# A change to a kernel

A Trainium2 kernel in raw Bass. Each change is traced through the code before it is run; then its result is given, and at the end why.

## The inputs

From the reference program:

~~~python
D_MODEL = 1024
BATCH = 1
SEQ = 1024
DEPTH = 2
GRID_W = 64
CTX_LEN = 256
HEAD_DIM = 64
N_FREQ = HEAD_DIM // 4
RET_HEADS = 4
SWA_Q_HEADS = 8
SWA_KV_HEADS = 2
GDN_HEADS = 4
RET_W = RET_HEADS * HEAD_DIM
SWA_W = SWA_Q_HEADS * HEAD_DIM
SWA_KV_W = SWA_KV_HEADS * HEAD_DIM
GDN_W = GDN_HEADS * HEAD_DIM
MIX_W = RET_W + SWA_W + GDN_W
IN_W = 4 * RET_W + SWA_W + 2 * SWA_KV_W + 4 * GDN_W + 4 * GDN_HEADS
WINDOW = 128
Q_BLOCK = 128
RET_CHUNK = 64
GDN_CHUNK = 64
CONV_W = 3
D_FF = ((8 * D_MODEL + 3 * 256 - 1) // (3 * 256)) * 256
ROPE_BASE = 10000.0
EPS = 1e-6
NEG_INF = -1e30
N_MOD = 6
kernel_name = 'hybrid_parallel_heads_dit_block'
_drawn_inputs = setup_inputs
def setup_inputs(seed: int = 0) -> dict:
    key = jax.random.key(seed)
    ks = jax.random.split(key, 20)
    def nrm(k, shape, scale):
        return jax.random.normal(k, shape, jnp.float32) * scale
    dt = jnp.exp(jax.random.uniform(ks[15], (DEPTH, 2, GDN_HEADS), jnp.float32,
                                    minval=np.log(1e-3), maxval=np.log(1e-1)))
    return {
        'x': nrm(ks[0], (BATCH, SEQ, D_MODEL), 1.0),
        'c': nrm(ks[1], (BATCH, D_MODEL), 1.0),
        'ctx': nrm(ks[2], (BATCH, CTX_LEN, D_MODEL), 1.0),
        'c_ctx': nrm(ks[3], (D_MODEL,), 1.0),
        'ada_w': nrm(ks[4], (DEPTH, D_MODEL, N_MOD * D_MODEL), 0.5 * D_MODEL ** -0.5),
        'ada_b': nrm(ks[5], (DEPTH, N_MOD * D_MODEL), 0.02),
        'norm_mix_w': 1.0 + nrm(ks[6], (DEPTH, D_MODEL), 0.02),
        'norm_ffn_w': 1.0 + nrm(ks[7], (DEPTH, D_MODEL), 0.02),
        'w_in': nrm(ks[8], (DEPTH, D_MODEL, IN_W), D_MODEL ** -0.5),
        'ret_rate': 5.0 + jnp.arange(RET_HEADS, dtype=jnp.float32) + nrm(ks[9], (DEPTH, 2, RET_HEADS), 0.1),
        'ret_norm_w': 1.0 + nrm(ks[10], (DEPTH, RET_W), 0.02),
        'swa_sinks': nrm(ks[11], (DEPTH, SWA_Q_HEADS), 1.0),
        'gdn_conv_w': nrm(ks[12], (DEPTH, CONV_W, 3 * GDN_W), CONV_W ** -0.5),
        'gdn_a_log': jnp.log(jax.random.uniform(ks[13], (DEPTH, 2, GDN_HEADS), jnp.float32,
                                                minval=1.0, maxval=16.0)),
        'gdn_dt_bias': dt + jnp.log(-jnp.expm1(-dt)),
        'gdn_norm_w': 1.0 + nrm(ks[14], (DEPTH, HEAD_DIM), 0.02),
        'w_out': nrm(ks[16], (DEPTH, MIX_W, D_MODEL), MIX_W ** -0.5),
        'w_ffn_in': nrm(ks[17], (DEPTH, D_MODEL, 2 * D_FF), D_MODEL ** -0.5),
        'w_ffn_out': nrm(ks[18], (DEPTH, D_FF, D_MODEL), D_FF ** -0.5),
        'final_norm_w': 1.0 + nrm(ks[19], (D_MODEL,), 0.02),
    }
def setup_inputs(seed=0):
    import zlib
    import numpy as np
    out = dict(_drawn_inputs(seed))
    spreads = {}
    factors = {'norm_mix_w': 7.427,
     'norm_ffn_w': 6.519,
     'ret_norm_w': 8.0,
     'swa_sinks': 8.0,
     'gdn_norm_w': 8.0,
     'final_norm_w': 2.833}
    for name, (base, spread) in spreads.items():
        noise = np.random.default_rng([zlib.crc32(name.encode()), seed]).standard_normal(out[name].shape)
        drawn = base * np.exp(spread * noise) if base else spread * noise
        out[name] = __import__('jax').numpy.asarray(drawn.astype(out[name].dtype))
    for name, factor in factors.items():
        out[name] = (out[name] * factor).astype(out[name].dtype)
    return out
~~~

## The kernel

This version passes the check below. Parts that the changes do not touch are left out, as marked.

~~~python
from contextlib import ExitStack
import numpy as np
import concourse.bass as bass
from concourse import mybir
ALU = mybir.AluOpType
ACT = mybir.ActivationFunctionType
AX = mybir.AxisListType
F32 = mybir.dt.float32
F32R = mybir.dt.float32r
P = 128
DM = 1024
KC = DM // P
CTX, LAT = 256, 1024
TOK = CTX + LAT
TILES = TOK // P
DEPTH = 2
HD = 64
RH, SH, GH = 4, 8, 4
# ... lines 19 to 35 left out
class Stage:
# ... lines 37 to 43 left out
    def ps(self, name, shape, dt=F32):
        return self.mem.enter_context(self.nc.psum_tensor(f"{self.name}_{name}", shape, dt))
# ... lines 46 to 66 left out
def modulating(nc, st, parts, cs, ada_w, ada_b, norms, ident, mods):
# ... lines 68 to 76 left out
    acc = [st.ps(f"m_acc{u}", [2, 512]) for u in range(2)]
    cols = st.ps("m_cols", [P, NM * 2])
# ... lines 79 to 95 left out
    def scalar(act):
        act.wait_ge(small_in, 16 + 32 * len(parts))
        act.activation(c_s[:], c_in[:], ACT.Silu).then_inc(silu_done, 1)
        with act.Fori(0, TURNS) as g:
            for u in range(2):
                act.wait_ge(acc_done[u], g + 1)
                act.activation(rows[:, bass.ds(g * 1024 + u * 512, 512)], acc[u][:], ACT.Copy).then_inc(row_done[u], 1)
        act.wait_ge(turned, 1)
        act.activation(product[:].rearrange("p m v -> p (m v)"), cols[:], ACT.Copy).then_inc(cols_out, 1)
# ... lines 105 to 118 left out
    def gpsimd(pool):
        pool.wait_ge(small_in, 16 + 32 * len(parts))
        pool.wait_ge(cols_out, 1)
        for i, (layer, first, n) in enumerate(parts):
            mod, amix, affn = mods[layer]
            here = slice(starts[i] * KC, (starts[i] + n) * KC)
            pool.tensor_tensor(mod[:, first * KC:(first + n) * KC, :], product[:, here, :],
                               bias[:, here].unsqueeze(2).broadcast_to([P, n * KC, 2]), ALU.add).then_inc(mod_done, 1)
# ... lines 127 to 130 left out
            pool.tensor_tensor(out[:], out[:], nw[:, i, :].unsqueeze(2).broadcast_to([P, KC, 2]), ALU.mult).then_inc(scale_done, 1)
        pool.wait_ge(scale_done, len(parts))
    return sync, scalar, tensor, gpsimd
def normed(nc, st, x, scale, mod, shift0, lo, hi_t, lo_t, ones, eps, bufs=None, ms=None):
    slices = token_slices(lo)
    if bufs is None:
        bufs = ([st.sb(f"sq{u}", [P, 512])[:] for u in range(2)], [st.sb(f"scaled{u}", [P, 512])[:] for u in range(2)],
                [st.sb(f"inv{s}", [P, n])[:] for s, (t0, n) in enumerate(slices)])
        ms = [st.ps(f"ms{s}", [P, 512]) for s in range(len(slices))]
# ... lines 140 to 143 left out
        for s, (t0, n) in enumerate(slices):
# ... lines 145 to 149 left out
        for s, (t0, n) in enumerate(slices):
# ... lines 151 to 154 left out
        for s, (t0, n) in enumerate(slices):
# ... lines 156 to 161 left out
        for s, (t0, n) in enumerate(slices):
# ... lines 163 to 165 left out
    def dve_norm(dve):
        def scale_one(i):
# ... lines 168 to 176 left out
            dve.scalar_tensor_tensor(scaled[i % 2][:, 0:n], x[:, k, t0:t0 + n], scale[:, k, v:v + 1], inv[s],
# ... lines 178 to 190 left out
def project(nc, layer, x, w_in, proj, mod, amix, ones, eps):
    with Stage(nc, f"prj{layer}") as st:
# ... lines 193 to 199 left out
        acc = [st.ps(f"acc{b}", [P, 512]) for b in range(5)]
# ... lines 201 to 206 left out
        with nc.Block() as block:
# ... lines 208 to 213 left out
            def split_hi(act, g):
                for k in range(KC):
# ... lines 216 to 220 left out
                    act.activation(w_hi[:, k, :], raw[:, k, :], ACT.Copy).then_inc(w_rounded, 1)
# ... lines 222 to 226 left out
            def _(act):
                act_norm(act, between=lambda act: split_hi(act, 0))
                def copy(g, t):
                    act.wait_ge(summed, g * TILES + t + 1)
                    act.wait_ge(stored[t % 5], (g * 2 + t // 5) * 16)
                    act.activation(out[:, t % 5, :], acc[t % 5][:, 0:GW], ACT.Copy).then_inc(copied[t % 5], 1)
                with act.Fori(0, GROUPS - 1) as g:
                    for t in range(0, TILES, 2):
                        copy(g, t)
                    split_hi(act, g + 1)
                for t in range(0, TILES, 2):
                    copy(GROUPS - 1, t)
            @block.vector
            def _(dve):
                split_lo(dve, 0)
                dve_norm(dve)
                def copy(g, t):
                    dve.wait_ge(summed, g * TILES + t + 1)
                    dve.wait_ge(stored[t % 5], (g * 2 + t // 5) * 16)
                    dve.tensor_copy(out[:, t % 5, :], acc[t % 5][:, 0:GW]).then_inc(copied[t % 5], 1)
                with dve.Fori(0, GROUPS - 1) as g:
                    for t in range(1, TILES - 1, 2):
                        copy(g, t)
                    split_lo(dve, g + 1)
                    copy(g, TILES - 1)
                for t in range(1, TILES, 2):
                    copy(GROUPS - 1, t)
# ... lines 254 to 280 left out
class WeightUnits:
# ... lines 282 to 295 left out
    def round(self, act, u, n):
        act.wait_ge(self.landed[u], n * 16 + 16)
        act.wait_ge(self.used[u], n + u)
        act.activation(self.hi[u][:], self.raw[u][:], ACT.Copy).then_inc(self.rounded[u], 1)
# ... lines 300 to 303 left out
    mm = pe.matmul(out, w_hi, b_hi, start=first, stop=False)
# ... lines 305 to 308 left out
def ffn(nc, layer, x, lo, units, mod, affn, ones, eps):
# ... lines 310 to 315 left out
    with Stage(nc, f"ffn{layer}") as st:
# ... lines 317 to 322 left out
        bank = [[st.ps(f"bank{i}{s}", [P, 512]) for s in range(len(slices))] for i in range(2)]
# ... lines 324 to 343 left out
        def act_up(act, j, c, n, b, before):
# ... lines 345 to 350 left out
            for s, (t0, ln) in enumerate(slices):
                act.wait_ge(free[1][s], b + 1)
                act.activation(a_hi[:, j, t0:t0 + ln], prod[:, t0:t0 + ln], ACT.Copy).then_inc(a_rounded, 1)
# ... lines 354 to 449 left out
C_ID, C_LE, C_GE, C_GT, C_LT, C_C0, C_C1, C_DIST = range(8)
def constants():
    l, i = np.arange(P)[:, None], np.arange(P)[None, :]
    same = (l // 64) == (i // 64)
    mats = [l == i, same & (l <= i), same & (l >= i), same & (l > i), same & (l < i),
            (l < 64) & (i >= 0), (l >= 64) & (i >= 0)]
    mats = [m.astype(np.float32) for m in mats] + [(i - l).astype(np.float32)]
    mats = np.stack(mats, 1)
# ... lines 458 to 460 left out
    qsteps = np.broadcast_to(np.stack([np.arange(P) + 1.0, P - np.arange(P) + 0.0]), (P, 2, P)).astype(np.float32)
# ... lines 462 to 470 left out
    return mats, tri, ksteps, qsteps, rope
# ... lines 472 to 475 left out
def prepare(nc, layer, proj, rope, conv_w, small, mats, tri, ksteps, qsteps, pack, feat, diag, tot, swq, swk):
    with Stage(nc, f"pre{layer}") as st:
        dual = lambda n, shape: [st.sb(f"{n}{u}", shape) for u in range(2)]
        pr = dual("pr", [P, IN_W])
        before, after = dual("before", [P, 768]), dual("after", [P, 768])
# ... lines 481 to 506 left out
        b_r, b_q, b_k, b_g, b_d, b_s, b_D, b_h = [st.ps(f"b_{n}", [P, 512]) for n in "rqkgdsDh"]
# ... lines 508 to 513 left out
        mat = lambda m: mats[:, m, :]
# ... lines 515 to 517 left out
        def per_head(ap8):
            return heads(ap8, 2).unsqueeze(3).broadcast_to(B4)
        def over_dirs(ap256):
            return heads(ap256, 4).unsqueeze(1).broadcast_to(B4)
# ... lines 522 to 531 left out
        with nc.Block() as block:
            @block.sync
            def _(sp):
# ... lines 535 to 565 left out
                for t0, t1 in ((0, 2), (2, TILES)):
                    sp.dma_start(ab[:, t0:t1, :], proj[row_of(t0):row_of(t0) + (t1 - t0) * P, G_A:IN_W].rearrange("(t p) n -> p t n", p=P)).then_inc(s["in_gates"], 16)
# ... lines 568 to 584 left out
            def _(act):
# ... lines 586 to 588 left out
                act.activation(lg[:], rate, ACT.Exp, scale=-float(np.log(2.0))).then_inc(s["lnready"], 1)
                act.wait_ge(s["lnready"], 1)
                act.activation(lg[:], lg[:], ACT.Ln, scale=-1.0, bias=one[:]).then_inc(s["lgn"], 1)
# ... lines 592 to 594 left out
                act.activation(be[:], bm[:], ACT.Exp, scale=-1.0).then_inc(s["be"], 1)
# ... lines 596 to 600 left out
                def tile(n, u, t):
# ... lines 602 to 608 left out
                    act.activation(es[:], b_s[:, 0:32], ACT.Exp).then_inc(s["es"], 1)
# ... lines 610 to 616 left out
                    act.activation(pk[u][:, T_RV:T_RV + 256], pr[u][:, R_V:R_V + 256], ACT.Copy).then_inc(s["rv"], 1)
# ... lines 618 to 620 left out
                    act.activation(sqT[:].rearrange("p a n -> p (a n)"), b_q[:], ACT.Copy, scale=0.125).then_inc(s["sqT"], 1)
                    got(s["turned_k"]); act.wait_ge(s["o_swk"], t * 16)
                    act.activation(skT[:], b_k[:, 0:P], ACT.Copy).then_inc(s["skT"], 1)
                    got(s["turned_r"]); act.wait_ge(o_feat[u], n * 32)
                    act.activation(ft[u][:, F_RQ:F_RQ + 4, :].rearrange("p a n -> p (a n)"), b_r[:], ACT.Copy).then_inc(s["ftr"], 1)
                    got(s["turned_g"]); spent(s["prod_e"], s["prod_o"])
                    act.activation(khT[:].rearrange("p a n -> p (a n)"), b_g[:, 0:256], ACT.Copy).then_inc(s["khT"], 1)
                    act.activation(qhT[:].rearrange("p a n -> p (a n)"), b_g[:, 256:512], ACT.Copy).then_inc(s["qhT"], 1)
                    got(s["turned_d"])
                    act.activation(ft[u][:, F_D:F_N, :].rearrange("p (d a) n -> p d a n", d=2)[:, :, F_GQD:F_GQD + 2, :],
                                   b_d[:].rearrange("p (d a n) -> p d a n", d=2, a=2), ACT.Copy).then_inc(s["ftd"], 1)
                tiles(act, tile)
            @block.gpsimd
            def _(pool):
# ... lines 635 to 648 left out
                def swap(n, u, t):
                    pool.wait_ge(in_main[u], n * 48 + 48); spent(t, s["rotated"])
                    for base, hs, at in ((R_Q, 8, 0), (S_Q, 10, 512)):
                        src = pr[u][:, base:base + hs * 64].rearrange("p (h a u f) -> p h a u f", h=hs, a=2, u=2)
                        dst = swp[:, at:at + hs * 64].rearrange("p (h a u f) -> p h a u f", h=hs, a=2, u=2)
                        for half in range(2):
                            for axis in range(2):
                                sn = rp[u][:, 1, 32 * axis + 16 * half:32 * axis + 16 * half + 16].unsqueeze(1).broadcast_to([P, hs, 16])
                                pool.tensor_tensor(dst[:, :, axis, half, :], src[:, :, axis, 1 - half, :], sn, ALU.mult).then_inc(s["swapped"], 1)
                def tile(n, u, t, last):
# ... lines 659 to 661 left out
                    pool.tensor_tensor(mb[:], tri[:].unsqueeze(2).broadcast_to(B4), per_head(of_tile(beta, t)), ALU.mult).then_inc(s["mb"], 1)
# ... lines 663 to 677 left out
            def _(dve):
                over_tiles = lambda ap8: ap8.unsqueeze(1).broadcast_to([P, TILES, 8])
# ... lines 680 to 688 left out
                dve.tensor_tensor(kd[:], heads(lg[:], 2), ksteps[:].unsqueeze(2).broadcast_to([P, 2, RH]), ALU.mult).then_inc(s["expo"], 1)
# ... lines 690 to 706 left out
                def tile(n, u, t):
# ... lines 708 to 715 left out
                    dve.tensor_tensor(gu[:], tri[:].unsqueeze(2).broadcast_to(B4), per_head(of_tile(g, t)), ALU.mult).then_inc(s["gu"], 1)
                    dve.wait_ge(s["turned_r"], t); dve.wait_ge(s["turned_q"], t); dve.wait_ge(s["turned_k"], t)
                    spent(s["rk"])
                    cos = lambda n: rp[u][:, 0, :].unsqueeze(1).broadcast_to([P, n, 64])
# ... lines 720 to 733 left out
                    dve.tensor_tensor(packed(u, T_RK, 512), over_dirs(hot[:, 256:512]), kd[:].unsqueeze(3).broadcast_to(B4), ALU.mult).then_inc(s["rk"], 1)
# ... lines 735 to 739 left out
                    dve.tensor_tensor(heads(kh[:], 4), heads(cv[:, 256:512], 4), rn[:, 4:8].unsqueeze(2).broadcast_to([P, 4, 64]), ALU.mult).then_inc(s["kh"], 1)
                    spent(s["qg"])
                    dve.scalar_tensor_tensor(heads(qh[:], 4), heads(cv[:, 0:256], 4), 0.125, rn[:, 0:4].unsqueeze(2).broadcast_to([P, 4, 64]),
# ... lines 743 to 751 left out
                    for d, col, q in ((0, F_D + F_RQD, s["ftf"]), (1, F_D + F_DN + F_RQD, s["ftb"])):
                        dve.tensor_tensor(ft[u][:, col:col + 2, :], b_r[:, 0:256].rearrange("p (a n) -> p a n", a=2), qd[:, d, :, :], ALU.mult).then_inc(q, 1)
# ... lines 754 to 764 left out
            def _(pe):
                def tile(n, u, t):
# ... lines 767 to 773 left out
                    for m, c0_, c1_, gcol in ((C_LE, 0, 4, 0), (C_GE, 4, 8, 4), (C_GT, 8, 12, 0), (C_LT, 12, 16, 4),
                                              (C_C0, 16, 24, 0), (C_C1, 24, 32, 0)):
                        mm = pe.matmul(b_s[:, c0_:c1_], mat(m), of_tile(g, t)[:, gcol:gcol + c1_ - c0_], start=True, stop=True)
# ... lines 777 to 782 left out
                    for c in range(4):
                        mm = pe.transpose(b_r[:, c * P:(c + 1) * P], hot[:, c * P:(c + 1) * P], mat(C_ID))
                    mm.then_inc(s["turned_r"], 1)
                    spent(s["sqT"])
                    for c in range(4):
                        mm = pe.transpose(b_q[:, c * P:(c + 1) * P], hp[:, c * P:(c + 1) * P], mat(C_ID))
                    mm.then_inc(s["turned_q"], 1)
                    spent(s["lt"], s["at"])
                    pe.transpose(b_k[:, 0:P], hot[:, 1024:1152], mat(C_ID)).then_inc(s["turned_k"], 1)
                    got(s["kh"], s["qh"]); spent(s["khT"], s["qhT"])
                    for c in range(4):
                        src = (kh, qh)[c // 2]
                        mm = pe.transpose(b_g[:, c * P:(c + 1) * P], src[:, (c % 2) * P:(c % 2 + 1) * P], mat(C_ID))
                    mm.then_inc(s["turned_g"], 1)
                    got(s["qg"]); spent(s["ftd"])
                    for c in range(4):
                        mm = pe.transpose(b_d[:, c * P:(c + 1) * P], qg[:, c // 2, 2 * (c % 2):2 * (c % 2) + 2, :], mat(C_ID))
# ... lines 800 to 802 left out
                    for odd, bank, q in ((0, b_h, s["prod_e"]), (1, b_k, s["prod_o"])):
                        for pair in range(2):
                            for c in range(2):
                                d, j = slice(64 * odd, 64 * odd + 64), slice(64 * c, 64 * c + 64)
                                for o, rhs in ((0, khT), (128, qhT)):
                                    at = 256 * odd + o + 64 * pair
                                    mm = pe.matmul(bank[j, at:at + 64], khT[d, pair, j], rhs[d, pair, j], start=True, stop=True)
                        mm.then_inc(q, 1)
                tiles(pe, tile)
def solve(nc, layer, diag, inv, beside):
    NB = 2 * TILES * GH
    with Stage(nc, f"slv{layer}") as st:
# ... lines 815 to 825 left out
        with nc.Block() as block:
# ... lines 827 to 835 left out
            def _(act):
                for d in range(2):
                    act.wait_ge(landed[d], 32)
                    act.activation(neg[d][:], n_in[d][:], ACT.Copy, scale=-1.0).then_inc(negated[d], 1)
# ... lines 840 to 846 left out
            def substitute(eng, d):
                eng.wait_ge(unit[d], 1)
                eng.wait_ge(negated[d], 1)
                for step in range(31):
# ... lines 851 to 855 left out
                    row = xt[d][:, :, cols, r].unsqueeze(3).broadcast_to([NB, 2, n_c, n_a])
                    n_col = neg[d][:, :, r, after].unsqueeze(2).broadcast_to([NB, 2, n_c, n_a])
# ... lines 858 to 879 left out
def join(nc, layer, pack, inv, feat, us):
    with Stage(nc, f"jn{layer}") as st:
        off = [st.sb(f"off{u}", [P, 8, P]) for u in range(2)]
        both = [st.sb(f"both{u}", [P, 16, P]) for u in range(2)]
# ... lines 884 to 886 left out
        u_o = [st.sb(f"u{d}", [P, 2, 2, HD]) for d in range(2)]
        w_o = [st.sb(f"w{d}", [P, 2, P]) for d in range(2)]
        b_y, b_g, b_u, b_w = [[st.ps(f"b_{n}{d}", [P, 512]) for d in range(2)] for n in "yguw"]
# ... lines 890 to 894 left out
        with nc.Block() as block:
# ... lines 896 to 920 left out
            def _(pe):
                with pe.Fori(0, TILES // 2) as n:
                    for u in range(2):
                        t = n * 2 + u
                        pe.wait_ge(landed[u], n * NL + NL)
                        for d in range(2):
                            pe.wait_ge(y_out[d], t)
                            for h in range(4):
                                mm = pe.matmul(b_y[d][:, h * P:(h + 1) * P], off[u][:, 4 * d + h, :], both[u][:, 4 * h + 2 + d, :], start=True, stop=True)
# ... lines 930 to 936 left out
                        for d in range(2):
# ... lines 938 to 945 left out
                            for h in range(4):
                                pair = slice(512 + 128 * (h // 2), 512 + 128 * (h // 2) + 128)
                                mm = pe.matmul(b_u[d][:, h * P:(h + 1) * P], xt[d][:, h, :], vn[u][:, pair], start=True, stop=True)
                            mm.then_inc(u_sum[d], 1)
            @block.scalar
            def _(act):
                with act.Fori(0, TILES // 2) as n:
                    for u in range(2):
                        t = n * 2 + u
                        for d in range(2):
                            act.wait_ge(y_sum[d], t + 1)
                            act.wait_ge(g_sum[d], t)
                            act.activation(y[d][:].rearrange("p h n -> p (h n)"), b_y[d][:], ACT.Copy).then_inc(y_out[d], 1)
                        for d in range(2):
                            act.wait_ge(w_sum[d], t + 1)
                            act.wait_ge(stored[d], t * 32)
                            act.activation(w_o[d][:].rearrange("p a n -> p (a n)"), b_w[d][:, 0:256], ACT.Copy).then_inc(w_out[d], 1)
# ... lines 963 to 995 left out
def scan(nc, layer, pack, feat, tot, us, small, mats, o_ret, o_gdn):
    with Stage(nc, f"scn{layer}") as st:
# ... lines 998 to 1005 left out
        S, Sg = st.sb("S", [P, 2, 2, P]), st.sb("Sg", [P, 2, 2, P])
# ... lines 1007 to 1012 left out
        b_z, b_o, b_S, b_k, b_r, b_R = [st.ps(f"b_{n}", [P, 512]) for n in ("z", "o", "S", "k", "r", "R")]
        s = signals(st, """set_in const zeroed rate_e lgs cds cdhs gths fars keeps egs masked1 mask_done
            in0 in1 z_sum z_done dS_sum Sg_done S_done o_sum o_out k_sum scored r_sum r_out dR_sum Rg_done R_done
# ... lines 1016 to 1019 left out
        dist = mats[:, C_DIST, :]
# ... lines 1021 to 1027 left out
        with nc.Block() as block:
# ... lines 1029 to 1061 left out
            def _(pool):
# ... lines 1063 to 1067 left out
                def body(n, u, t, tb):
                    for c in range(2):
                        pool.wait_ge(s["S_done"], t * 4 + 2 * c)
                        for d, tt, cc in ((0, t, c), (1, tb, 1 - c)):
                            g = gth[:, bass.ds(tt, 1), cc, d, :].rearrange("p a n -> p (a n)").unsqueeze(2).broadcast_to([P, 2, P])
                            pool.tensor_tensor(Sg[:, d], S[:, d], g, ALU.mult).then_inc(s["Sg_done"], 1)
                        if c == 0:
                            pool.wait_ge(s["R_done"], t * 2)
                            pool.tensor_tensor(Rg[:], R[:], cdh[:].unsqueeze(3).broadcast_to([P, 2, 2, P]), ALU.mult).then_inc(s["Rg_done"], 1)
                tile_pairs(pool, body)
            @block.scalar
            def _(act):
                act.wait_ge(s["set_in"], 32)
                act.wait_ge(s["const"], 1)
                act.activation(lg[:], sm[:, 2, :], ACT.Exp, scale=-float(np.log(2.0))).then_inc(s["rate_e"], 1)
                act.wait_ge(s["rate_e"], 1)
                act.activation(lg[:], lg[:], ACT.Ln, scale=-1.0, bias=one[:]).then_inc(s["lgs"], 1)
                act.wait_ge(s["lgs"], 1)
                act.activation(cd[:].rearrange("p d a q -> p (d a q)"), lg[:], ACT.Exp, scale=float(P)).then_inc(s["cds"], 1)
                act.wait_ge(s["fars"], 2)
                for h in range(4):
                    if h:
                        act.wait_ge(s["masked1"], h)
                    for d in range(2):
                        act.activation(eg[:, d, :], far[:, d, :], ACT.Exp, scale=lg[:, 4 * d + h:4 * d + h + 1]).then_inc(s["egs"], 1)
                def body(n, u, t, tb):
                    for c in range(2):
                        act.wait_ge(s["o_sum"], t * 2 + c + 1)
                        for d, tt, cc in ((0, t, c), (1, tb, 1 - c)):
                            act.activation(o_gdn[:, d, :, bass.ds(tt * P + 64 * cc, 64)],
                                           b_o[:, 0:256].rearrange("p (a n) -> p a n", a=2)[:, :, half(d)], ACT.Copy).then_inc(s["o_out"], 1)
                        if c == 0:
                            act.wait_ge(s["r_sum"], t + 1)
                            for d, tt in ((0, t), (1, tb)):
                                act.activation(o_ret[:, d, :, bass.ds(tt * P, P)],
                                               b_r[:, 256 * d:256 * d + 256].rearrange("p (a n) -> p a n", a=2), ACT.Copy,
                                               scale=0.125).then_inc(s["r_out"], 1)
# ... lines 1105 to 1153 left out
            def _(pe):
                pe.wait_ge(s["zeroed"], 8)
                def body(n, u, t, tb):
                    pe.wait_ge(in_s[u], n * NL + NL)
                    for c in range(2):
# ... lines 1159 to 1192 left out
                                h = 2 * a + p
                                mm = pe.matmul(b_o[half(p), a * P:(a + 1) * P], z[:, h * 64:h * 64 + 64],
                                               kaz[c][u][:, :, T_AT + h * 64:T_AT + h * 64 + 64], start=False, stop=(a == 1))
                        mm.then_inc(s["o_sum"], 1)
                        if c == 0:
                            pe.wait_ge(s["r_out"], t * 2)
                            pe.wait_ge(s["R_done"], t * 2)
                            for d in range(2):
                                for a in range(2):
                                    at = 256 * d + 128 * a
                                    pe.matmul(b_r[:, at:at + P], R[:, d, a, :], fd[u][:, d, F_RQD + a, :], start=(d == 0 and a == 0), stop=False)
                            pe.wait_ge(s["scored"], t + 1)
                            for a in range(2):
                                for p in range(2):
                                    h = 2 * a + p
                                    mm = pe.matmul(b_r[half(p), a * P:(a + 1) * P], rkv[u][:, 0, 256 + h * 64:256 + h * 64 + 64], scores[:, h, :], start=False, stop=(a == 1))
                            mm.then_inc(s["r_sum"], 1)
                tile_pairs(pe, body)
def window(nc, layer, t0, proj, swq, swk, sinks, mats, ys_hi, ys_lo):
    NT = TILES - t0
    G = NT * SH
    with Stage(nc, f"win{layer}") as st:
        k_raw, k_hi = [[st.sb(f"{n}{u}", [P, TOK], dt) for u in range(2)] for n, dt in (("k_raw", F32), ("k_hi", F32R))]
        k_lo = [st.sb(f"k_lo{u}", [HD, TOK], F32R) for u in range(2)]
        values = st.sb("values", [P, TILES, P])
        sink, nsink = st.sb("sink", [P, SH]), st.sb("nsink", [P, SH])
        ident, edge = st.sb("ident", [P, P], F32R), st.sb("edge", [P, 2, P], F32R)
        q_raw = [[st.sb(f"q_raw{i}{u}", [P, 4, P]) for u in range(2)] for i in range(2)]
        q_two = [[st.sb(f"q_two{i}{u}", [P, 4, P], F32R) for u in range(2)] for i in range(2)]
        top, nmax = [[st.sb(f"{n}{i}", [P, SH]) for i in range(2)] for n in ("top", "nmax")]
        part, shifted, esink, den, rden = [[st.sb(f"{n}{i}", [P, SH]) for i in range(2)] for n in ("part", "shifted", "esink", "den", "rden")]
        prob = [st.sb(f"prob{i}", [P, 5 * P]) for i in range(2)]
        probT = [st.sb(f"probT{i}", [P, 5, P]) for i in range(4)]
# ... lines 1226 to 1232 stand in the diff
        q_in = [st.sem(f"q_in{i}") for i in range(2)]
        def blocks(T):
            t = T + t0
            local = [] if t < 2 else [b for b in (t - 1, t, t + 1) if 2 <= b < TILES]
            return local, local + [0, 1]
        def head(g):
            T, i = g // SH, g % SH
            return T, i % 2, i // 2, (i % 2) * 4 + i // 2
        def split(T):
            n = len(blocks(T)[1])
            return (n + 1) // 2, n
        with nc.Block() as block:
            @block.sync
            def _(sp):
                def queries(T):
                    for u in range(2):
                        for half in range(2):
                            sp.dma_start(q_raw[T % 2][u][64 * half:64 * half + 64], swq[T + t0, 64 * u:64 * u + 64]).then_inc(q_in[T % 2], 16)
                for u in range(2):
                    for half in range(2):
                        sp.dma_start(k_raw[u][64 * half:64 * half + 64, :], swk[64 * u:64 * u + 64, P:P + TOK]).then_inc(k_in[u], 16)
                    if u == 0:
                        queries(0)
                sp.dma_start(sink[:], sinks[layer]).then_inc(s["set_in"], 16)
                sp.dma_start(values[:, 0:2, :], proj[R0 + 1:R0 + 1 + CTX, S_V:S_V + P].rearrange("(b p) n -> p b n", p=P)).then_inc(s["set_in"], 16)
                sp.dma_start(values[:, 2:TILES, :], proj[row_of(2):row_of(2) + LAT, S_V:S_V + P].rearrange("(b p) n -> p b n", p=P)).then_inc(s["set_in"], 16)
                queries(1)
                for T in range(2, NT):
                    sp.wait_ge(s["q_split"], 2 * (T - 1))
                    queries(T)
            @block.gpsimd
            def _(pool):
                def queries(T):
                    i = T % 2
                    pool.wait_ge(q_in[i], (T // 2 + 1) * 64)
                    if T >= 2:
                        pool.wait_ge(s["s_sum"], (T - 1) * SH)
# ... lines 1270 to 1278 left out
                for T in range(NT):
                    pool.wait_ge(s["y_rounded"], T + 1)
                    pool.wait_ge(s["q_split"], 2 * min(T + 2, NT))
                    tok = slice((T + t0) * P, (T + t0 + 1) * P)
                    pool.tensor_tensor(ys_lo[:, :, tok], yf[T % 2][:].rearrange("p (c n) -> p c n", c=4), ys_hi[:, :, tok].bitcast(F32),
                                       ALU.subtract).then_inc(s["y_split"], 1)
                    if T + 2 < NT:
                        queries(T + 2)
            @block.tensor
            def _(pe):
                def scores(g):
# ... lines 1290 to 1294 left out
                        pe.wait_ge(s["k_split"], g + 1)
                    if g % SH < 2:
                        pe.wait_ge(s["q_split"], 2 * T + u + 1)
                    if g >= 2:
                        pe.wait_ge(s["e_done"], g - 1)
                    q, out = q_two[T % 2][u][:, c, :], b_s[g % 2]
                    n = len(local) * P
                    if n:
                        k0 = local[0] * P
                        pe.matmul(out[:, 512 - n:512], q, k_hi[u][:, k0:k0 + n], start=True, stop=False)
                        pe.matmul(out[:, 512 - n:512], q_two[T % 2][u][0:HD, c, :], k_lo[u][:, k0:k0 + n], start=False, stop=False)
                        if len(local) == 3:
                            both = out[:, 128:512].rearrange("p (b n) -> p b n", b=3)[:, 0::2, :]
                            pe.matmul(both, ident[:], edge[:], start=False, stop=True)
                        elif local[0] == T + t0:
                            pe.matmul(out[:, 384:512], ident[:], edge[:, 1, :], start=False, stop=True)
                        else:
                            pe.matmul(out[:, 256:384], ident[:], edge[:, 0, :], start=False, stop=True)
                    pe.matmul(out[:, 512:512 + CTX], q, k_hi[u][:, 0:CTX], start=True, stop=False)
                    pe.matmul(out[:, 512:512 + CTX], q_two[T % 2][u][0:HD, c, :], k_lo[u][:, 0:CTX], start=False, stop=True).then_inc(s["s_sum"], 1)
                def turn(g):
                    n0, n = split(head(g)[0])
                    pe.wait_ge(s["e_done"], g + 1)
                    if g:
                        pe.wait_ge(s["t0_out"], g)
                        pe.wait_ge(s["t1_out"], g)
                    for b in range(n):
                        bank = b_t0[:, b * P:(b + 1) * P] if b < n0 else b_t1[:, (b - n0) * P:(b - n0 + 1) * P]
                        mm = pe.transpose(bank, prob[g % 2][:, b * P:(b + 1) * P], mats[:, C_ID, :])
                    mm.then_inc(s["t_sum"], 1)
                def attend(pair):
                    T, _, c, _ = head(2 * pair)
                    keys = blocks(T)[1]
                    if pair == 0:
# ... lines 1329 to 1350 stand in the diff
                scores(1)
                for g in range(G):
                    turn(g)
                    if g + 2 < G:
                        scores(g + 2)
                    if g % 2 == 0 and g:
                        attend(g // 2 - 1)
                    if g % SH == 1 and g > SH:
                        spread(g // SH - 1)
                attend(G // 2 - 1)
                spread(NT - 1)
            @block.vector
            def _(dve):
                dve.wait_ge(s["set_in"], 48)
                dve.tensor_scalar(nsink[:], sink[:], -1.0, None, ALU.mult).then_inc(s["ready"], 1)
                dve.tensor_scalar(edge[:, 0, :], mats[:, C_DIST, :], 0.0, NEG, ALU.is_lt, ALU.mult).then_inc(s["ready"], 1)
                dve.tensor_scalar(edge[:, 1, :], mats[:, C_DIST, :], 0.0, NEG, ALU.is_gt, ALU.mult)
                for u in range(2):
                    dve.wait_ge(s["k_rounded"], u + 1)
                    dve.tensor_tensor(k_lo[u][:], k_raw[u][0:HD, :], k_hi[u][0:HD, :].bitcast(F32), ALU.subtract).then_inc(s["k_split"], 1)
                def maximum(g):
                    T, u, c, h = head(g)
                    n = len(blocks(T)[0]) * P
                    i = T % 2
                    dve.wait_ge(s["s_sum"], g + 1)
                    if T >= 2 and g % SH == 0:
                        dve.wait_ge(s["esinks"], T - 1)
                        dve.wait_ge(s["shifts"], T - 1)
                    dve.tensor_reduce(top[i][:, h:h + 1], b_s[g % 2][:, 512 - n:512 + CTX], AX.X, ALU.max, negate=True).then_inc(s["topped"], 1)
                    dve.wait_ge(s["topped"], g + 1)
                    dve.tensor_tensor(nmax[i][:, h:h + 1], top[i][:, h:h + 1], nsink[:, h:h + 1], ALU.min).then_inc(s["m_done"], 1)
                def copy(g):
                    n0, n = split(head(g)[0])
                    dve.wait_ge(s["t_sum"], g + 1)
                    if g >= 4:
                        dve.wait_ge(s["pv_sum"], g // 2 - 1)
                    dve.tensor_copy(probT[g % 4][:, n0:n, :].rearrange("p b n -> p (b n)"), b_t1[:, 0:(n - n0) * P]).then_inc(s["t1_out"], 1)
                def shift(T):
                    i = T % 2
                    dve.wait_ge(s["m_done"], (T + 1) * SH)
                    if T >= 2:
                        dve.wait_ge(s["esinks"], T - 1)
                    dve.tensor_tensor(shifted[i][:], sink[:], nmax[i][:], ALU.add).then_inc(s["shifts"], 1)
                def invert(T):
                    i = T % 2
                    dve.wait_ge(s["esinks"], T + 1)
                    dve.wait_ge(s["e_done"], (T + 1) * SH)
                    if T >= 2:
                        dve.wait_ge(s["rdens"], T - 1)
                    dve.tensor_tensor(den[i][:], part[i][:], esink[i][:], ALU.add).then_inc(s["dens"], 1)
                    dve.wait_ge(s["dens"], T + 1)
                    if T >= 2:
                        dve.wait_ge(s["r_sum"], T - 1)
# ... lines 1404 to 1423 stand in the diff
                        weigh(T - 1)
                invert(NT - 1)
                weigh(NT - 1)
            @block.scalar
            def _(act):
                for u in range(2):
                    act.wait_ge(k_in[u], 32)
                    act.activation(k_hi[u][:], k_raw[u][:], ACT.Copy).then_inc(s["k_rounded"], 1)
                    if u == 0:
                        act.activation(ident[:], mats[:, C_ID, :], ACT.Copy).then_inc(s["ready"], 1)
                def exponentials(g):
                    T, u, c, h = head(g)
                    n = len(blocks(T)[0]) * P
                    i = T % 2
                    act.wait_ge(s["m_done"], g + 1)
                    if g >= 2:
                        act.wait_ge(s["t_sum"], g - 1)
                    if T >= 2 and g % SH == 0:
                        act.wait_ge(s["dens"], T - 1)
                    act.activation(prob[g % 2][:, 0:n + CTX], b_s[g % 2][:, 512 - n:512 + CTX], ACT.Exp, bias=nmax[i][:, h:h + 1],
                                   accum_out=part[i][:, h:h + 1]).then_inc(s["e_done"], 1)
                def sinks_of(T):
                    i = T % 2
                    act.wait_ge(s["shifts"], T + 1)
                    if T >= 2:
                        act.wait_ge(s["dens"], T - 1)
                    act.activation(esink[i][:], shifted[i][:], ACT.Exp).then_inc(s["esinks"], 1)
                def copy(g):
                    n0, n = split(head(g)[0])
                    act.wait_ge(s["t_sum"], g + 1)
                    if g >= 4:
                        act.wait_ge(s["pv_sum"], g // 2 - 1)
                    act.activation(probT[g % 4][:, 0:n0, :].rearrange("p b n -> p (b n)"), b_t0[:, 0:n0 * P], ACT.Copy).then_inc(s["t0_out"], 1)
                def scale_out(T):
# ... lines 1458 to 1464 stand in the diff
                    act.activation(ys_hi[:, :, tok], yf[T % 2][:].rearrange("p (c n) -> p c n", c=4), ACT.Copy).then_inc(s["y_rounded"], 1)
                exponentials(0)
                for g in range(G):
                    T, i = g // SH, g % SH
                    if g + 1 < G:
                        exponentials(g + 1)
                    if i == SH - 2:
                        sinks_of(T)
                    copy(g)
                    if i == 1 and T:
                        scale_out(T - 1)
                    if i == 3 and T:
                        round_output(T - 1)
                scale_out(NT - 1)
                round_output(NT - 1)
def gated(nc, layer, t0, proj, norm_w, mats, o_ret, o_gdn, yr_hi, yr_lo, eps):
    NG = (TILES - t0) // 2
    W = 2 * P
    with Stage(nc, f"gate{layer}") as st:
        gin = [st.sb(f"gin{u}", [P, 2, 512]) for u in range(2)]
        nw = st.sb("nw", [P, 4])
        mean = st.sb("mean", [P, P])
        os_, sq, sg, logs, root, y1, yf = (st.sb(n, [P, 4, W]) for n in ("os", "sq", "sg", "logs", "root", "y1", "yf"))
        b_g, b_m = [[st.ps(f"b_{n}{i}", [P, 512]) for i in range(2)] for n in "gm"]
        s = signals(st, "set_in mean0 mean1 in0 in1 added squared turned silued summed logged rooted normed gated rounded split sp_passed")
        ins = (s["in0"], s["in1"])
        with nc.Block() as block:
            @block.sync
            def _(sp):
                sp.dma_start(nw[:], norm_w[layer]).then_inc(s["set_in"], 16)
                for g in range(NG):
                    if g >= 2:
                        sp.wait_ge(s["turned"], g - 1)
                    row = row_of(t0 + 2 * g)
                    for half, col in ((0, R_G), (1, G_Z)):
                        sp.dma_start(gin[g % 2][:, :, 256 * half:256 * half + 256],
                                     proj[row:row + W, col:col + 256].rearrange("(b p) n -> p b n", p=P)).then_inc(ins[g % 2], 16)
            @block.gpsimd
            def _(pool):
                pool.memset(mean[:], 0.0).then_inc(s["mean0"], 1)
                pool.wait_ge(s["mean0"], 1)
                for p in range(2):
                    r = slice(64 * p, 64 * p + 64)
                    pool.memset(mean[r, r], 1.0 / HD).then_inc(s["mean1"], 1)
                pool.wait_ge(s["mean1"], 2)
                with pool.Fori(0, NG) as g:
                    tok = bass.ds(g * W + t0 * P, W)
                    pool.wait_ge(s["normed"], g)
                    pool.wait_ge(s["squared"], g)
# ... lines 1514 to 1516 left out
            def _(pe):
                pe.wait_ge(s["mean1"], 2)
                for g in range(NG):
# ... lines 1520 to 1522 left out
                    for c in range(4):
                        for b in range(2):
                            at = (c % 2) * W + b * P
                            mm = pe.transpose(b_g[c // 2][:, at:at + P], gin[g % 2][:, b, c * P:(c + 1) * P], mats[:, C_ID, :])
# ... lines 1527 to 1535 left out
            def _(act):
                with act.Fori(0, NG) as g:
# ... lines 1538 to 1546 left out
                    act.activation(root[:], logs[:], ACT.Exp, scale=-0.5).then_inc(s["rooted"], 1)
# ... lines 1548 to 1552 left out
                    for i, c in ((0, 0), (1, 2)):
                        act.activation(yr_hi[:, c:c + 2, tok], yf[:, 2 * i:2 * i + 2, :], ACT.Copy).then_inc(s["rounded"], 1)
            @block.vector
            def _(dve):
                dve.wait_ge(s["set_in"], 16)
                with dve.Fori(0, NG) as g:
# ... lines 1559 to 1561 left out
                    dve.tensor_tensor(y1[:], os_[:], root[:], ALU.mult).then_inc(s["normed"], 1)
# ... lines 1563 to 1565 left out
                    for c in range(4):
                        dve.scalar_tensor_tensor(yf[:, c, :], y1[:, c, :], nw[:, c:c + 1], sg[:, c, :], ALU.mult, ALU.mult).then_inc(s["gated"], 1)
                    dve.wait_ge(s["rounded"], g * 2 + 2)
                    for i, c in ((0, 0), (1, 2)):
                        dve.tensor_tensor(yr_lo[:, c:c + 2, tok], yf[:, 2 * i:2 * i + 2, :], yr_hi[:, c:c + 2, tok].bitcast(F32),
                                          ALU.subtract).then_inc(s["split"], 1)
def mixed(nc, layer, lo, x, units, mod, ys, yr):
# ... lines 1573 to 1575 left out
    with Stage(nc, f"mix{layer}") as st:
        w = WeightUnits(st, units)
        bank = [[st.ps(f"bank{u}{s}", [P, 512]) for s in range(NS)] for u in range(2)]
# ... lines 1579 to 1620 left out
def final(nc, x, norm_w, out, ones, eps):
    with Stage(nc, "fin") as st:
# ... lines 1623 to 1626 left out
        ms = [st.ps(f"ms{s}", [P, 512]) for s in range(2)]
# ... lines 1628 to 1686 left out
def program(nc, x_in, cs, ada_w, ada_b, norm_mix, norm_ffn, w_in, small, sinks, conv_w, mix_norm, w_out, w_ffn,
# ... lines 1688 to 1698 left out
    with ExitStack() as mem:
# ... lines 1700 to 1702 left out
        mats, tri, ksteps, qsteps = sb("mats", [P, 8, P]), sb("tri", [P, 2, HD]), sb("ksteps", [P, 2]), sb("qsteps", [P, 2, P])
# ... lines 1704 to 1706 left out
        begin(nc, [(x[:], x_in), (mats[:], mats_in), (tri[:], tri_in), (ksteps[:], ksteps_in), (qsteps[:], qsteps_in)],
              [proj[a:b, S_V:G_Z] for a, b in pads] + [swk[:, 0:P], swk[:, TOK + P:TOK + 2 * P]],
              [(ones[:], 1.0 / DM), (eps[:], EPS)])
        for layer in range(DEPTH):
# ... lines 1711 to 1713 left out
            if layer == 0:
                modulation(nc, [mix_part(0)], cs, ada_w, ada_b, (norm_mix, norm_ffn), mats[:, C_ID, :], mods)
            project(nc, layer, x, w_in, proj, mod, amix, ones, eps)
            prepare(nc, layer, proj, rope, conv_w, small, mats, tri, ksteps, qsteps, pack, feat, diag, tot, swq, swk)
            parts = [rest_part(layer)] + ([mix_part(layer + 1)] if layer + 1 < DEPTH else [])
            solve(nc, layer, diag, inv, lambda st: modulating(nc, st, parts, cs, ada_w, ada_b, (norm_mix, norm_ffn), mats[:, C_ID, :], mods))
            join(nc, layer, pack, inv, feat, us)
            with Stage(nc, f"o{layer}") as so:
                ys = [so.sb(f"ys_{n}", [P, 4, TOK], F32R) for n in ("hi", "lo")]
                window(nc, layer, t0, proj, swq, swk, sinks, mats, *ys)
                o_ret, o_gdn = so.sb("o_ret", [P, 2, 2, TOK]), so.sb("o_gdn", [P, 2, 2, TOK])
                scan(nc, layer, pack, feat, tot, us, small, mats, o_ret, o_gdn)
                yr = [so.sb(f"yr_{n}", [P, 4, TOK], F32R) for n in ("hi", "lo")]
                gated(nc, layer, t0, proj, mix_norm, mats, o_ret, o_gdn, *yr, eps)
# ... lines 1728 to 1743 left out
def mixed_rows():
    rows = np.arange(DM)
    c, u, d = np.arange(4)[:, None, None], np.arange(2)[None, :, None], np.arange(HD)[None, None, :]
    rows[256:768] = (256 + (u * 4 + c) * HD + d).reshape(-1)
    return rows
def kernel(**inputs):
# ... lines 1750 to 1753 left out
    spread = lambda v: np.broadcast_to(v.reshape(1, -1), (P, v.size))
    mats, tri, ksteps, qsteps, rope = constants()
    tokens = np.concatenate([a["ctx"][0], a["x"][0]], 0)
    arrays = {
# ... lines 1758 to 1764 left out
        "small": np.stack([np.stack([spread(a[n][l]) for n in ("gdn_a_log", "gdn_dt_bias", "ret_rate")], 1) for l in range(DEPTH)]),
        "sinks": np.stack([spread(v) for v in a["swa_sinks"]]),
        "conv_w": np.broadcast_to(a["gdn_conv_w"][:, None], (DEPTH, P, 3, 768)),
# ... lines 1768 to 1771 left out
        "mats_in": mats, "tri_in": tri, "ksteps_in": ksteps, "qsteps_in": qsteps, "rope": rope,
# ... lines 1773 to 1781 left out
~~~

## The check

Each version is built for the chip and then run in the instruction-level simulator with its race detector on. The run must end, and the outputs must be finite and agree with the reference within bounds. A version can fail by a data race, a semaphore race, a deadlock, NaN or inf, wrong values, a read of memory that it has not written, or a refusal by the build. The simulator fills memory that was never written with NaN and refuses most reads of bytes that still belong to an earlier tile. The race detector takes semaphore waits and drains, with what follows from them, as order. Queue order serves between TensorE's matmuls and transposes, except in the row-tile case below; on another engine it does not order a compute instruction's write after an earlier compute instruction's read, whatever the distance. It also counts as data races, when nothing orders them, two engines on one PSUM bank and 32-partition quadrant, reads included; two matmuls from different row tiles of one tiling mode into one bank and quadrant; and two Pool instructions in which different Q7 cores both read or both write the same 16 partitions, the cores being counted from each operand's start partition. A wait on an engine's compute instruction covers its earlier compute instructions. Most reads of SBUF or PSUM bytes last written under another tensor's name are refused, padding included.

## Change 1, to the kernel above

~~~diff
--- before.py
+++ after.py
@@ -1226,7 +1226,8 @@
         scale = st.sb("scale", [P, 4 * P])
         yf = [st.sb(f"yf{i}", [P, 4 * P]) for i in range(2)]
         b_s = [st.ps(f"b_s{i}", [P, 1024]) for i in range(2)]
-        b_t0, b_t1, b_y, b_r = [st.ps(f"b_{n}", [P, 512]) for n in ("t0", "t1", "y", "r")]
+        b_t0, b_t1, b_y0, b_y1 = [st.ps(f"b_{n}", [P, 512]) for n in ("t0", "t1", "y0", "y1")]
+        b_y = (b_y0, b_y1)
         s = signals(st, """set_in k_in0 k_in1 ready k_rounded k_split q_rounded q_split s_sum topped m_done e_done t_sum t0_out t1_out pv_sum
             shifts esinks dens rdens r_sum r_out y_done y_rounded y_split""")
         k_in = [s["k_in0"], s["k_in1"]]
@@ -1329,22 +1330,22 @@
                         pe.wait_ge(s["set_in"], 48)
                     pe.wait_ge(s["t0_out"], 2 * pair + 2)
                     pe.wait_ge(s["t1_out"], 2 * pair + 2)
-                    if c == 0 and T:
-                        pe.wait_ge(s["y_done"], T)
+                    if c == 0 and T >= 2:
+                        pe.wait_ge(s["y_done"], T - 1)
                     for b, tile in enumerate(keys):
                         for u in range(2):
                             d = slice(64 * u, 64 * u + 64)
-                            mm = pe.matmul(b_y[d, c * P:(c + 1) * P], values[:, tile, d], probT[(2 * pair + u) % 4][:, b, :],
+                            mm = pe.matmul(b_y[T % 2][d, c * P:(c + 1) * P], values[:, tile, d], probT[(2 * pair + u) % 4][:, b, :],
                                            start=(b == 0), stop=(b == len(keys) - 1))
                     mm.then_inc(s["pv_sum"], 1)
                 def spread(T):
                     pe.wait_ge(s["rdens"], T + 1)
                     if T:
-                        pe.wait_ge(s["r_out"], T)
+                        pe.wait_ge(s["r_out"], 2 * T)
                     for c in range(4):
                         for u in range(2):
                             d, h = slice(64 * u, 64 * u + 64), u * 4 + c
-                            mm = pe.matmul(b_r[d, c * P:(c + 1) * P], rden[T % 2][:, h:h + 1].broadcast_to([P, HD]), mats[:, C_ID, :],
+                            mm = pe.matmul(b_s[c // 2][d, 768 + (c % 2) * P:768 + (c % 2 + 1) * P], rden[T % 2][:, h:h + 1].broadcast_to([P, HD]), mats[:, C_ID, :],
                                            start=True, stop=True)
                     mm.then_inc(s["r_sum"], 1)
                 scores(0)
@@ -1404,20 +1405,20 @@
                     dve.reciprocal(rden[i][:], den[i][:]).then_inc(s["rdens"], 1)
                 def weigh(T):
                     dve.wait_ge(s["pv_sum"], 4 * T + 4)
-                    dve.wait_ge(s["r_out"], T + 1)
+                    dve.wait_ge(s["r_out"], 2 * T + 2)
                     if T >= 2:
                         dve.wait_ge(s["y_split"], T - 1)
-                    dve.tensor_tensor(yf[T % 2][:], b_y[:], scale[:], ALU.mult).then_inc(s["y_done"], 1)
+                    dve.tensor_tensor(yf[T % 2][:], b_y[T % 2][:], scale[:], ALU.mult).then_inc(s["y_done"], 1)
                 maximum(0)
                 maximum(1)
                 shift_after, G1 = SH - 2, G - 1
                 for g in range(G):
                     T, i = g // SH, g % SH
+                    copy(g)
                     if g + 2 < G:
                         maximum(g + 2)
                     if i == SH - 3:
                         shift(T)
-                    copy(g)
                     if i == 0 and T:
                         invert(T - 1)
                     if i == 2 and T:
@@ -1458,7 +1459,8 @@
                     act.wait_ge(s["r_sum"], T + 1)
                     if T:
                         act.wait_ge(s["y_done"], T)
-                    act.activation(scale[:], b_r[:], ACT.Copy).then_inc(s["r_out"], 1)
+                    for i in range(2):
+                        act.activation(scale[:, 256 * i:256 * i + 256], b_s[i][:, 768:1024], ACT.Copy).then_inc(s["r_out"], 1)
                 def round_output(T):
                     tok = slice((T + t0) * P, (T + t0 + 1) * P)
                     act.wait_ge(s["y_done"], T + 1)
~~~

### Trace

**Step 1. Hunks in order.**
- Allocation: `b_y` and `b_r` become `b_y0` and `b_y1`, one bank each, with the tuple `b_y`. `b_r` is gone.
- `attend`: the `y_done` wait changes from `T` (for T at least 1) to `T - 1` (for T at least 2), and the output goes to `b_y[T % 2]`.
- `spread`: the `r_out` wait becomes `2 * T`, and the output goes to `b_s[c // 2]` columns 768 to 1023, partitions `d`.
- `weigh`: it waits for `r_out` at `2 * T + 2` and reads `b_y[T % 2]`.
- DVE loop: `copy(g)` moves ahead of `maximum(g + 2)` and `shift(T)`.
- `scale_out`: two ACT reads of `b_s[i][:, 768:1024]` into halves of `scale`, each raising `r_out` by 1.

**Step 2. PSUM space and shape.** `b_s` is two tensors of 1024 fp32, 4096 bytes each, so 4 banks. `b_t0`, `b_t1`, `b_y0` and `b_y1` take 4 more. The total is 8 of 8, the same as before. A `spread` output is 128 columns: c = 0 gives `b_s[0]` 768:896, c = 1 gives 896:1024, and c = 2, 3 give the same columns of `b_s[1]`. Every one stays inside the second bank (512 to 1023). ACT copies 256 columns from each tensor into `scale` 0:256 and 256:512, which matches c = 0..3 in order. Operands are legal: TensorE writes PSUM, and ACT reads it.

**Step 3. Counts on `r_out`.** `scale_out(T)` brings the total to 2T + 2. `spread(T)` waits for 2T, which is the end of `scale_out(T - 1)`. `weigh(T)` waits for 2T + 2, the end of its own. Only ACT increments it, so no other increments can meet the waits. The counts agree.

**Step 4. Does the double `b_y` hold?** `attend` for T = 2 writes `b_y[0]` after `y_done` reaches 1, so `weigh(0)` has read it. For T = 1 it writes `b_y[1]`, not used before. `weigh(0)` may run beside it, but on `b_y[0]`, another bank. For the last T the wait is T - 1, which `weigh(T - 2)` meets. `weigh(T)` itself waits for `pv_sum` at 4T + 4. This closes.

**Step 5. Can the moved `copy(g)` cause a deadlock?** Take g = 0. `copy(0)` waits for `t_sum` 1 from `turn(0)`, which needs `e_done` 1, which needs `m_done` 1 from `maximum(0)`, issued before the loop. `maximum(2)` then waits for `s_sum` 3 from `scores(2)`, which follows `turn(0)` on PE and needs `e_done` 1. At g = 9, `copy(9)` needs `turn(9)`, which needs `e_done` 10; `exponentials(9)` needs `maximum(9)`, issued at DVE trip 7. It also needs `pv_sum` 3 from `attend(2)`, issued at PE trip 6. At the last trip no `maximum` follows. ACT issues `exponentials(g + 1)` before its `copy(g)`, and that one needs `maximum(g + 1)` from DVE trip g - 1. No cycle appears.

**Step 6. Cycles through `spread`.** `spread(0)` comes at PE trip 9 and needs `rdens` 1. `invert(0)` is at DVE trip 8, after `copy(8)` and `maximum(10)`. `maximum(10)` needs `scores(10)`, PE trip 8. `invert(0)` needs `e_done` 8 and `esinks` 1, both earlier on ACT. `scale_out(0)` at ACT trip 9 needs `r_sum` 1, and before it comes `exponentials(10)`, which needs `m_done` 11, from DVE trip 8. This terminates.

**Step 7. Who else is in the second banks of `b_s` when `spread(0)` writes?** PE trip 9 runs `turn(9)`, `scores(11)`, then, as g % 8 == 1 and g > 8, `spread(0)`. `scores(11)` writes `b_s[1]`, context part 512:768, and raises `s_sum` to 12. At once `maximum(11)` on DVE may go: it follows `copy(9)`, waits only for `s_sum` 12, and reads `b_s[1][:, 512 - n:768]`, all 128 partitions.

What `spread(0)` waits for is `rdens` 1 (its `if T` wait is absent). `rdens` 1 comes from `invert(0)` at DVE trip 8. A wait on it covers DVE's earlier instructions, up to `maximum(10)`. `maximum(11)` stands at DVE trip 9, later than that, so nothing orders it before `spread(0)`. Nor does it wait for `r_sum`: its waits before that read are `s_sum` 12 and, at g % SH == 0 with T at least 2 only, `esinks` and `shifts`. So PE writes `b_s[1]` 768:1024 for c = 2, 3 while DVE may read 512:768 of that same bank in the same quadrants. The columns are disjoint, but the Trainium skill's PSUM page says collisions go by bank and quadrant, and a different address in the same bank still collides.

**Step 8. The same question for `b_s[0]`.** It holds `scores(10)` from PE trip 8. Its readers are `maximum(10)`, covered by `rdens` 1, and `exponentials(10)` on ACT, which reads `b_s[0][:, 512 - n:512 + CTX]`. The last `e_done` wait on PE before `spread(0)` is `turn(9)`'s, for 10, which covers exponentials 0 to 9. `scores(11)` asks for `e_done` 10 too. `exponentials(10)` raises it to 11, which PE first asks for in `turn(10)`, after `spread(0)`. In the other direction, `exponentials(10)` waits for `m_done` 11 and `t_sum` 9, neither of which follows `spread(0)`. A PE write for c = 0, 1 and an ACT read on one bank are therefore unordered as well.

**Step 9. The read side.** `scale_out(0)` is issued at ACT trip 9 after `exponentials(10)` and `copy(9)`. PE trip 10 runs `turn(10)`, then `scores(12)`, which waits for `e_done` 11. That is `exponentials(10)`, ahead of `scale_out(0)` on ACT, so it does not cover the latter. `scores(12)` writes `b_s[0]` 512:768 beside the ACT read of `b_s[0]` 768:1024. `maximum(11)` on DVE is also free against the ACT read of `b_s[1]`. Values would be intact, since `start=True` clears bits and not data and no `spread` sum accumulates.

**Step 10. Middle and last trips.** At PE trip 17, `spread(1)` meets `maximum(19)` and `exponentials(18)` in the same way. `spread(NT - 1)` at the end follows `invert(NT - 1)`, with `e_done` at G, so it is quiet. The flaw recurs in every inner tile, in both layers.

**Step 11. Weighing.** No deadlock or count fault was found, and space is full but legal. Values would come out right if the accesses were harmless. The missing order between `spread(0)` and both `maximum(11)` and `exponentials(10)` does not depend on timing, because no wait path joins them; the race detector counts two engines on one bank and quadrant. The forecast is a data race in the second banks of `b_s`, first met around `spread(0)` in layer 0's window.

Verdict before the run: it fails with a data race (chance of passing: 3 in 100).

### Result

The version failed with a data race.

~~~text
PsumBankConflict: PSUM bank conflict (core 0): PE WRITE(win0_b_s0) and the earlier Activation READ(win0_b_s0) both use PSUM bank 1, partitions 0-31, and nothing orders them: the earlier instruction is Activation instruction #343 and engine PE is only synchronized with Activation instructions through #342.
Prior Instruction I-5823 : ACT Activation wait:S[win0_t_sum]>=9 out=[dt.float32@win0_prob0_set:[[640, 128], [1, 256]], dt.float32@win0_part1_set+1:[[8, 128], [1, 1]]] in=[dt.float32@win0_b_s0_set+512:[[1024, 128], [1, 256]], dt.float32@win0_nmax1_set+1:[[8, 128], [1, 1]], 1, 0] func=ActivationFunctionType.Exp  update:S[win0_e_done]++1
Current Instruction I-3611 :  PE Matmult wait:S[win0_rdens]>=1 out=[dt.float32@win0_b_s0_set+768:[[1024, 64], [1, 128]]] in=[dt.float32@mats_set:[[1024, 128], [1, 128]], dt.float32@win0_rden0_set:[[8, 128], [0, 64]]] start_tensor_calc=True stop_tensor_calc=True tile_size=(128, 64) tile_position=(0, 0) 
~~~

## Trying a fix

Step 8 found it: I-5823, Activation #343 with `win0_t_sum` at 9, is `exponentials(10)`; I-3611, with `win0_rdens` at 1, is `spread(0)`'s first write. PE is ordered only through #342. Steps 7 and 9 give the companion accesses that the patch must also order.

~~~diff
--- before.py
+++ after.py
@@ -1353,10 +1353,12 @@
                 for g in range(G):
                     turn(g)
+                    if g % SH == 1 and g > SH:
+                        pe.wait_ge(s["e_done"], g + 2)
+                        spread(g // SH - 1)
+                        pe.wait_ge(s["r_out"], 2 * (g // SH))
                     if g + 2 < G:
                         scores(g + 2)
                     if g % 2 == 0 and g:
                         attend(g // 2 - 1)
-                    if g % SH == 1 and g > SH:
-                        spread(g // SH - 1)
                 attend(G // 2 - 1)
                 spread(NT - 1)
~~~

At g = 9, `e_done` 11 covers `exponentials(10)` and, through `m_done`, `maximum(10)`; `r_out` 2 then holds `scores(11)` and `scores(12)` behind both scale reads. The new risk is a deadlock, but `exponentials(10)`, `copy(9)` and `scale_out(0)` need only `scores(10)`, `turn(9)` and `spread(0)`. `invert(0)` follows `maximum(10)`, not `maximum(11)`. The final spread already follows `e_done` at G. Space is unchanged, so a pass is likely. Chance of passing: 92 in 100.

The patched version passed the check.

The pass confirms `spread` and `scale_out` can share the second banks of `b_s` once ordered. The forecast's "need only" is false: `copy(9)` also asks for `pv_sum` 3, from `attend(2)`, issued at PE trip 6. The patch cures the fault, chip unrun, and keeps the whole change. It gives up overlap: `scores(11)` now follows both reads of `scale_out(0)`. No run tested the `e_done` wait, the `r_out` wait or the move alone.

## Why change 1 failed

The rule is in the check's text and the Trainium skill's PSUM page: order between engines goes by bank and quadrant, not by address. Before the change `spread` wrote `b_r`, a bank that no score used, and that kept it apart from the scores' readers. A chip is harmed if the two accesses overlap: the page measures error 1004 and wrong data for the reader. How often they overlap was not run.

The trace in hindsight. Step 8 decided it: it names the pair in `b_s[0]` and the missing `e_done` 11.

One slip, also in step 8: "The last `e_done` wait on PE before `spread(0)` is `turn(9)`'s". The last is that of `scores(11)`, `g - 1` = 10; the value is the same, so the finding stands.

The further pairs in steps 7 and 9 (`maximum(11)` in `b_s[1]`, `scale_out(0)` against `scores(12)` and `maximum(11)`) recount as unordered but are not in the message, which stops at one. The patched version orders them: `scores(11)` waits for `r_out` 2, and `maximum(11)` and `scores(12)` follow it. Its pass also bears out the counts in step 3 and the double `b_y` in step 4, whose lines it keeps. The deadlock traces in steps 5 and 6 recount as sound, but the patched version runs `spread(0)` ahead of `scores(11)`, so its pass is for another order on PE.

To carry over. When a PSUM result moves into unused columns of a bank that already serves another pipeline, list every engine that touches any column of that bank and quadrant, and, wherever the two are on different engines, find a wait, direct or through other engines, between each access and the new write, and between each access and the new read.
